# A change to a kernel

A Trainium2 kernel in Tile for eight cores. Each change is traced through the code before it is run; then its result is given, and at the end why.

## The inputs

From the reference program:

~~~python
D_MODEL = 1024
BATCH = 1
SEQ = 1024
DEPTH = 2
GRID_W = 64
CTX_LEN = 256
N_MIXERS = 4
MIX_CONV = 0
MIX_POOL = 1
MIX_MLA = 2
MIX_CHUNK = 3
BRANCH = D_MODEL
EPS = 1e-6
CONV_WIDTH = 31
POOL_WINDOWS = (2, 4, 8, 16)
POOL_GROUP = BRANCH // len(POOL_WINDOWS)
MLA_HEADS = D_MODEL // 128
MLA_NOPE = 128
MLA_ROPE = 64
MLA_V = 128
MLA_Q_RANK = 3 * D_MODEL // 8
MLA_KV_RANK = D_MODEL // 4
MLA_KVC = MLA_KV_RANK + MLA_ROPE
MLA_SCALE = (MLA_NOPE + MLA_ROPE) ** -0.5
ROPE_THETA = 10000.0
Q_BLOCK = 128
CHUNK = 128
CHUNK_GROUPS = 8
CHUNK_GC = BRANCH // CHUNK_GROUPS
kernel_name = 'hybrid_interleaved_diffusion_block'
_drawn_inputs = setup_float32
def setup_float32(seed: int = 0) -> dict:
    key = jax.random.key(0)
    ks = iter(jax.random.split(key, 40))
    def nrm(shape, s):
        return jax.random.normal(next(ks), shape, jnp.float32) * s
    nA, nB, nC, nD = (_n_layers_of(k) for k in range(N_MIXERS))
    D, E = D_MODEL, BRANCH
    HQK = MLA_HEADS * (MLA_NOPE + MLA_ROPE)
    HKV = MLA_HEADS * (MLA_NOPE + MLA_V)
    HV = MLA_HEADS * MLA_V
    return {
        'x': nrm((BATCH, SEQ, D), 1.0),
        'c': nrm((BATCH, D), 1.0),
        'ctx': nrm((BATCH, CTX_LEN, D), 1.0),
        'c_ctx': nrm((D,), 1.0),
        'norm_g': 1.0 + nrm((DEPTH, D), 0.05),
        'w_mod': nrm((DEPTH, D, 3 * D), 0.5 * D ** -0.5),
        'b_mod': nrm((DEPTH, 3 * D), 0.01),
        'cv_w_in': nrm((nA, D, 3 * E), D ** -0.5),
        'cv_dw': nrm((nA, CONV_WIDTH, E), CONV_WIDTH ** -0.5),
        'cv_db': nrm((nA, E), 0.01),
        'cv_ln_g': 1.0 + nrm((nA, E), 0.05),
        'cv_ln_b': nrm((nA, E), 0.01),
        'cv_w_out': nrm((nA, E, D), E ** -0.5),
        'pl_w_in': nrm((nB, D, 2 * E), D ** -0.5),
        'pl_w_grp': nrm((nB, len(POOL_WINDOWS), POOL_GROUP, POOL_GROUP), POOL_GROUP ** -0.5),
        'pl_scale': 1.0 + nrm((nB, E), 0.05),
        'pl_w_out': nrm((nB, E, D), E ** -0.5),
        'ml_w_in': nrm((nC, D, MLA_KVC + MLA_Q_RANK + HV), D ** -0.5),
        'ml_q_norm': 1.0 + nrm((nC, MLA_Q_RANK), 0.05),
        'ml_kv_norm': 1.0 + nrm((nC, MLA_KV_RANK), 0.05),
        'ml_w_uq': nrm((nC, MLA_Q_RANK, HQK), MLA_Q_RANK ** -0.5),
        'ml_w_ukv': nrm((nC, MLA_KV_RANK, HKV), MLA_KV_RANK ** -0.5),
        'ml_nope_norm': 1.0 + nrm((nC, 2, MLA_NOPE), 0.05),
        'ml_rope_norm': 1.0 + nrm((nC, 2, MLA_ROPE), 0.05),
        'ml_w_out': nrm((nC, HV, D), HV ** -0.5),
        'ch_w_in': nrm((nD, D, 3 * E), D ** -0.5),
        'ch_ln_g': 1.0 + nrm((nD, E), 0.05),
        'ch_ln_b': nrm((nD, E), 0.01),
        'ch_w_s': nrm((nD, CHUNK_GROUPS, CHUNK, CHUNK), CHUNK ** -0.5),
        'ch_b_s': 1.0 + nrm((nD, CHUNK, CHUNK_GROUPS), 0.05),
        'ch_w_out': nrm((nD, E, D), E ** -0.5),
    }
def setup_float32(seed=0):
    import zlib
    import numpy as np
    out = dict(_drawn_inputs(seed))
    spreads = {}
    factors = {'norm_g': 3.738,
     'b_mod': 6.801,
     'cv_db': 8.0,
     'cv_ln_g': 8.0,
     'cv_ln_b': 33.185,
     'pl_scale': 6.262}
    for name, (base, spread) in spreads.items():
        noise = np.random.default_rng([zlib.crc32(name.encode()), seed]).standard_normal(out[name].shape)
        drawn = base * np.exp(spread * noise) if base else spread * noise
        out[name] = jnp.asarray(drawn.astype(out[name].dtype))
    for name, factor in factors.items():
        out[name] = (out[name] * factor).astype(out[name].dtype)
    return out
def setup_inputs():
    return {k: jnp.asarray(v).astype(jnp.bfloat16) for k, v in setup_float32(0).items()}
~~~

## The kernel

This version passes the check below.

~~~python
import numpy as np
import ml_dtypes
import concourse.bass as bass
from concourse import mybir
from concourse.libnrt import PhysicalAddress, get_dma_mask_from_physical, logical_to_physical_core_id
BF = mybir.dt.bfloat16
F32 = mybir.dt.float32
ACT = mybir.ActivationFunctionType
ALU = mybir.AluOpType
AX = ("core_a", "core_b", "hbm")
EPS = 1e-6
P = 128
H = 144
def input_shard_spec():
    return {
        "x": (None, AX, None),
        "w_mod": (None, None, AX),
        "b_mod": (None, AX),
        "cv_dw": (None, None, AX),
        "cv_db": (None, AX),
    }
def _consts():
    bf = ml_dtypes.bfloat16
    cm = np.zeros((P, 256), np.float32)
    cm[:, :P] = np.eye(P)
    cm[np.arange(P), P + np.arange(P) % 32] = 1
    L = 1024
    tab = np.zeros((8, P, 544), np.float32)
    for core in range(8):
        t = core * P + np.arange(P)
        for g in range(4):
            h = 1 << g
            tab[core, :, g * P:(g + 1) * P] = 1.0 / (np.minimum(t + h, L) - np.maximum(t - h, 0))
        for w in range(2):
            i = core * P - 8 + 16 * w + np.arange(P)
            tab[core, :, 512 + w] = (i >= 0) & (i < L)
        tab[core, :, 530 + core] = 1
        for i in range(8):
            if core > 0:
                tab[core, (core - 1) * 16 + 8 + i, 514 + i] = 1
            if core < 7:
                tab[core, (core + 1) * 16 + i, 522 + i] = 1
    return cm.astype(bf), tab.reshape(8 * P, 544).astype(bf)
def kernel(tc, ins, outs):
    nc = tc.nc
    out = outs[0]
    cm_np, tab_np = _consts()
    cm_d = nc.inline_tensor(cm_np, name="cmask")
    tab_d = nc.inline_tensor(tab_np, name="ctab")
    G8 = [list(range(8))]
    V, S, T, PL = nc.vector, nc.scalar, nc.tensor, nc.gpsimd
    dma = nc.sync.dma_start
    dma2 = nc.scalar.dma_start
    pools = [tc.tile_pool(name="sb", bufs=1), tc.tile_pool(name="ps", bufs=8, space=bass.MemoryType.PSUM)]
    sb, pp = [p.__enter__() for p in pools]
    def st(shape, dt=BF, name=None, tag=None):
        return sb.tile(shape, dt, name=name, tag=tag or name)
    def ps(dt=F32, name="psb"):
        return pp.tile([P, 512 if dt == F32 else 1024], dt, name=name, tag="ps")
    def after(a, b, sync=False):
        cls = mybir.DependencyClass.Sync if sync else mybir.DependencyClass.NoSync
        tc.add_manual_dep(a.ins, b.ins.name, mybir.DependencyInfo(cls, mybir.DependencyReason.DATA), reason="order")
        return a
    vrc = st([8, P], BF, "vrc")
    vra = st([22, P], BF, "vra")
    cm = st([P, 256], BF, "cm")
    xo = st([P, 1024], BF, "xo")
    wm = [st([P, 8, 384], BF, f"wm{i}") for i in range(2)]
    wmr = [ins["w_mod"][i].rearrange("(k p) n -> p k n", p=P) for i in range(2)]
    dma(out=xo[:], in_=ins["x"][0])
    dma2(out=cm[:], in_=cm_d[:, :])
    dma(out=wm[0][:], in_=wmr[0])
    dma(out=vrc[:], in_=ins["c"][0].rearrange("(k p) -> k p", p=P))
    ident = cm[:, 0:P]
    mask = cm[:, P:P + 32]
    ones = st([P, P], BF, "ones")
    V.memset(ones[:], 1.0)
    onesf = st([P, P], F32, "onesf")
    PL.memset(onesf[:], 1.0)
    nhalf = st([P, 2], F32, "nhalf")
    V.memset(nhalf[:], -0.5)
    warm = st([P, 1], BF, "warm")
    S.activation(warm[:], ones[:, 0:1], ACT.Silu)
    dma(out=vra[0:16, :], in_=ins["norm_g"][:, :].rearrange("a (k p) -> (a k) p", p=P))
    dma(out=vra[16:22, :], in_=ins["b_mod"][:, :].rearrange("a (m p) -> (a m) p", p=P))
    xe = st([16, 1024], BF, "xe")
    pid = nc.sync.partition_id()
    w0 = st([P, 8, 3, P], BF, "w0")
    wi = ins["cv_w_in"][0].rearrange("(k p) n -> p k n", p=P)
    def load_w0(j):
        return dma(out=w0[:, :, j, :], in_=wi[:, :, bass.ds(pid * P + j * 1024, P)])
    load_w0(1)
    dma(out=xe[0:8, :], in_=ins["x"][0, 0:8, :])
    dma(out=xe[8:16, :], in_=ins["x"][0, 120:128, :])
    vrb = st([32, P], BF, "vrb")
    PL.memset(vrb[:], 0.0)
    dwr = st([31, P], BF, "dwr")
    dma(out=dwr[:], in_=ins["cv_dw"][0])
    dma(out=vrb[0:8, :], in_=ins["cv_ln_g"][0].rearrange("(k p) -> k p", p=P))
    dma(out=vrb[8:16, :], in_=ins["cv_ln_b"][0].rearrange("(k p) -> k p", p=P))
    dma(out=vrb[24:25, :], in_=ins["cv_db"][:, :])
    marks = st([P, 16], BF, "marks")
    nmark = [0]
    def mark():
        n = nmark[0]
        nmark[0] += 1
        return after(PL.memset(marks[0:1, n:n + 1], 0.0), cc.last_trigger)
    xg = [st([P, 8, 2, P], BF, f"xg{i}") for i in range(4)]
    modg = [st([P, 8, 3], F32, f"modg{i}") for i in range(2)]
    edg = st([P, 1024], BF, "edg")
    sgr = st([P, 8, H], BF, "sgr")
    yrx = st([P, 8, H + 4], BF, "yrx")
    V.memset(yrx[:], 1.0)
    yr = yrx[:, :, 2:H + 2]
    gtb = st([P, 8, P], BF, "gtb")
    shared = xg + modg + [edg, sgr, yrx, gtb]
    ctx = tc.collective(replica_groups=G8, shared_outs=[t[:] for t in shared], sems=len(shared) + 4)
    cc = ctx.__enter__()
    sem = {id(t): s for t, s in zip(shared, cc.sems)}
    fsem = cc.sems[len(shared):]
    def gather(dst, src, pat):
        inc = cc.remote_dma_broadcast_einops(dst[:], src, remote_sem=sem[id(dst)], repeat=pat)
        cc.wait_inc(sem[id(dst)], inc, acquire=[dst[:]])
        return mark()
    def a2a(dst, src_tile):
        src = src_tile[:]
        src = bass.AP(src.tensor, src.offset, [list(src.ap[0]), [P, 8], [1, H]])
        view = dst[:, :, 2:H + 2] if dst is yrx else dst[:]
        inc = cc.remote_dma_broadcast_einops(view, src, remote_sem=sem[id(dst)],
                                             rearrange="R p S f -> S p R f")
        cc.wait_inc(sem[id(dst)], inc, acquire=[dst[:]])
        return mark()
    def spin(n, src, dep=None, w=512):
        pj = ps(F32, "pj")
        for _ in range(n):
            r = T.matmul(pj[:, 0:w], ident, src, start=True, stop=True)
            if dep is not None:
                after(r, dep)
        return r
    ss2 = st([P, 2], F32, "ss2")
    ssx = st([P, 1], F32, "ssx")
    junk = st([P, 512], BF, "junk")
    junk2 = st([P, 512], BF, "junk2")
    S.activation(junk[:], xo[:, 0:512], ACT.Square, scale=1.0 / 32, accum_out=ss2[:, 0:1])
    V.scalar_tensor_tensor(junk2[:], xo[:, 512:1024], 1.0 / 1024, xo[:, 512:1024], ALU.mult, ALU.mult, accum_out=ss2[:, 1:2])
    rx = st([P, 1], F32, "rx")
    rxo = V.scalar_tensor_tensor(rx[:], ss2[:, 0:1], EPS, ss2[:, 1:2], ALU.add, ALU.add)
    PL.tensor_tensor(rx[:], rx[:], nhalf[:, 0:1], ALU.pow)
    xh = st([P, 1024], BF, "xh")
    xs = st([P, 8, P], BF, "xs")
    xT = st([P, 8, H], BF, "xT")
    tpx = ps(BF, "tpx")
    pch = [None]
    def pc(r):
        if pch[0] is not None:
            after(r, pch[0])
        pch[0] = r
        return r
    def warmup(n, w):
        pj = ps(F32, "pj")
        for _ in range(n):
            pc(T.matmul(pj[:, 0:w], ident, xo[:, 0:w], start=True, stop=True))
    for k in range(8):
        t = T.transpose(tpx[:, k * P:(k + 1) * P], xo[:, k * P:(k + 1) * P], ident)
        if k == 0:
            after(t, rxo, True)
        pc(t)
    warmup(1, 256)
    def prep_x(i):
        c = slice(256 * i, 256 * i + 256)
        V.tensor_scalar(xh[:, c], xo[:, c], rx[:], None, ALU.mult)
        tp = ps(BF, "tp")
        for j in range(2):
            pc(T.transpose(tp[:, j * P:(j + 1) * P], xh[:, (2 * i + j) * P:(2 * i + j + 1) * P], ident))
        return tp
    def send_x(i, tp, dep=None):
        r = (S.copy if i == 1 else V.tensor_copy)(xs[:, 2 * i:2 * i + 2, :].rearrange("p k f -> p (k f)"), tp[:, 0:256])
        if dep is not None:
            after(r, dep, True)
        return gather(xg[i], xs[:, 2 * i:2 * i + 2, :], "R p k f -> S p R k f")
    cp0 = send_x(0, prep_x(0))
    warmup(1, 256)
    tv = ps(BF, "tv")
    pc(T.transpose(tv[:, 0:8], vrc[:, :], ident[0:8, 0:8]))
    vecc = st([P, 8], F32, "vecc")
    V.tensor_copy(vecc[:], tv[:, 0:8])
    tva = ps(BF, "tva")
    pc(T.transpose(tva[:, 0:22], vra[:, :], ident[0:22, 0:22]))
    sc_ = st([P, 8], BF, "silc")
    vec = st([P, 22], F32, "vec")
    V.tensor_copy(vec[:], tva[:, 0:22])
    silc = S.activation(sc_[:], vecc[:], ACT.Silu)
    after(S.copy(xT[:, :, 8:136], tpx[:, :].rearrange("p (k f) -> p k f", k=8)), silc)
    tp1 = prep_x(1)
    tp2 = prep_x(2)
    mods = [st([P, 3], F32, f"mods{i}") for i in range(2)]
    def mod(i, w, dep=None, vdep=None):
        pm = ps(F32, "pm")
        for m in range(3):
            for k in range(8):
                r = T.matmul(pm[:, 32 * m:32 * m + w], wm[i][:, k, m * P:(m + 1) * P], sc_[:, k:k + 1].broadcast_to([P, w]),
                             start=k == 0, stop=k == 7, skip_group_check=True)
                if dep is not None:
                    after(r, dep)
                else:
                    pc(r)
                    if m == 1 and k == 7:
                        pmm1 = r
        if vdep is not None:
            return pm
        m = V.tensor_tensor(mods[i][:], pm[:, 0:96:32], vec[:, 16 + 3 * i:19 + 3 * i], ALU.add)
        gather(modg[i], mods[i][:], "R p m -> S p R m")
        return (r if dep is not None else pmm1), m
    def mod_vec(i, dep=None):
        A = st([P, 8], F32, f"A{i}")
        mg = modg[i][:].rearrange("p r m -> p (r m)")
        a = V.scalar_tensor_tensor(A[:], mg[:, 8:16], 1.0, vec[:, 8 * i:8 + 8 * i], ALU.add, ALU.mult)
        if dep is not None:
            after(a, dep)
        return A, mg[:, 0:8], mg[:, 16:24]
    pmm, modv = mod(0, 24)
    A0, sh0, gt0 = mod_vec(0)
    after(load_w0(0), pmm, True)
    tp3 = prep_x(3)
    send_x(1, tp1, modv)
    send_x(2, tp2, modv)
    cp3 = send_x(3, tp3, modv)
    edgm = gather(edg, xe[:], "R p f -> S (R p) f")
    after(load_w0(2), cp3, True)
    warmup(1, 512)
    pdw = ps(F32, "pdw")
    for p in range(4):
        for j in range(4):
            pc(T.matmul(pdw[32 * p:32 * p + 32, 8 * j:8 * j + 8], dwr[:, 32 * j:32 * j + 32], ident[0:31, p:32:4],
                        start=True, stop=True, tile_position=(0, 32 * p), skip_group_check=True))
    warmup(4, 512)
    lasttp = pch[0]
    after(dma(out=wm[1][:], in_=wmr[1]), cp3, True)
    tab = st([P, 544], BF, "tab")
    vrs = st([1, 1024], BF, "vrs")
    after(dma(out=vrs[:], in_=ins["pl_scale"][:, :]), cp3, True)
    after(dma(out=tab[:], in_=tab_d[bass.ds(pid * P, P), :]), cp3, True)
    sel = tab[:, 514:530]
    wo0 = st([P, 8, 1024], BF, "wo0")
    wo1 = st([P, 8, 1024], BF, "wo1")
    wpl = st([P, 8, 2048], BF, "wpl")
    wgrp = st([P, 4, 2, 256], BF, "wgrp")
    wo0r = ins["cv_w_out"][0].rearrange("(k p) n -> p k n", p=P)
    wo1r = ins["pl_w_out"][0].rearrange("(k p) n -> p k n", p=P)
    wplr = ins["pl_w_in"][0].rearrange("(k p) n -> p k n", p=P)
    for k0, k1 in ((0, 4), (4, 8)):
        after(dma(out=wo0[:, k0:k1, :], in_=wo0r[:, k0:k1, :]), cp3, True)
    sh0b = st([P, 8], BF, "sh0b")
    V.tensor_copy(sh0b[:], sh0)
    w0s = st([P, 3, 8, P], BF, "w0s")
    def scale_w0(j, k0=0, k1=8):
        for k in range(k0, k1):
            w = (PL if j == 2 else V).tensor_scalar(w0s[:, j, k, :], w0[:, k, j, :], A0[:, k:k + 1], None, ALU.mult)
            if j == 2:
                after(w, edgm)
        return w
    bias0 = st([P, 3], F32, "bias0")
    scale_w0(1)
    lasts0 = scale_w0(0)
    pin = [[ps(F32, "pin") for _ in range(2)] for _ in range(2)]
    pl = [lasttp]
    def inproj(j, h, i, kks=(0, 1)):
        for kk in kks:
            k = 2 * i + kk
            pl[0] = after(T.matmul(pin[h][j][:, :], w0s[:, j, k, :], xg[i][:, 4 * h:4 * h + 4, kk, :], start=k == 0, stop=k == 7),
                          pl[0])
        return pl[0]
    pb0 = ps(F32, "pb0")
    def bias_mm(n, j, dep):
        for k in range(8):
            m = T.matmul(pb0[:, n:n + 1], w0[:, k, j, :], sh0b[:, k:k + 1], start=k == 0, stop=k == 7, skip_group_check=True)
            after(m, dep)
        return m
    for h in range(2):
        r = inproj(1, h, 0)
    tvb = ps(BF, "tvb")
    after(T.transpose(tvb[:, 0:32], vrb[:, :], ident[0:32, 0:32]), r)
    pinb = bias_mm(0, 1, r)
    for h in range(2):
        pin0 = inproj(0, h, 0)
    pin1 = bias_mm(2, 0, pin0)
    for j, h, i, kks in ((1, 0, 1, (0, 1)), (0, 0, 1, (0, 1)), (1, 1, 1, (0, 1)), (0, 1, 1, (0, 1)),
                         (1, 0, 2, (0, 1)), (0, 0, 2, (0,)), (1, 0, 3, (0, 1)), (0, 0, 2, (1,)), (0, 0, 3, (0, 1)),
                         (1, 1, 2, (0, 1)), (1, 1, 3, (0, 1)), (0, 1, 2, (0,))):
        lastb1 = inproj(j, h, i, kks)
    V.tensor_scalar(bias0[:, 0:1], pb0[:, 0:1], 0.5, None, ALU.mult)
    V.tensor_copy(bias0[:, 2:3], pb0[:, 2:3])
    vecb = st([P, 32], F32, "vecb")
    V.tensor_copy(vecb[:], tvb[:, 0:32])
    lng, lnb, db = vecb[:, 0:8], vecb[:, 8:16], vecb[:, 24:25]
    dwt = st([P, 4, 8], BF, "dwt")
    S.copy(dwt[:].rearrange("p j q -> p (j q)"), pdw[:, 0:32])
    w4 = st([P, 4, 8, 32], BF, "w4")
    for j in range(4):
        after(V.tensor_tensor(w4[:, j], dwt[:, j, :].unsqueeze(2).broadcast_to([P, 8, 32]),
                              mask.unsqueeze(1).broadcast_to([P, 8, 32]), ALU.mult), lasts0)
    YW = 1024 + 32
    y4 = st([P, 4, YW], BF, "y4")
    PL.memset(y4[:, :, 0:16], 0.0)
    PL.memset(y4[:, :, 1024:YW], 0.0)
    th = st([P, 1024], BF, "th")
    ygp = st([P, 4 + 1024 + 8], BF, "ygp")
    PL.memset(ygp[:, 0:4], 0.0)
    PL.memset(ygp[:, 1028:1036], 0.0)
    sgp = st([P, 1024 + 16], BF, "sgp")
    ycp = st([P, 1024 + 16], BF, "ycp")
    for t in (sgp, ycp):
        PL.memset(t[:, 0:8], 0.0)
        PL.memset(t[:, 1032:1040], 0.0)
    def glu_t(h):
        sl = slice(512 * h, 512 * h + 512)
        return S.activation(th[:, sl], pin[h][1][:, :], ACT.Tanh, scale=0.5, bias=bias0[:, 0:1])
    def glu_p(h):
        sl = slice(512 * h, 512 * h + 512)
        return V.tensor_scalar(th[:, sl], th[:, sl], 1.0, None, ALU.add)
    def glu_d(h, dep):
        sl = slice(512 * h, 512 * h + 512)
        return after(V.scalar_tensor_tensor(ygp[:, 4 + 512 * h:516 + 512 * h], pin[h][0][:, :], bias0[:, 2:3], th[:, sl],
                                            ALU.add, ALU.mult), dep)
    def rep_mm(acc, j, n0, off, n):
        for p in range(4):
            rows = slice(0, P) if n < 512 else slice(32 * j, 32 * j + 32)
            m = T.matmul(acc[32 * p:32 * p + 32, n0:n0 + n], ident[rows, 32 * j:32 * j + 32], ygp[rows, off + p:off + p + n],
                         start=True, stop=True, tile_position=(rows.start, 32 * p), skip_group_check=True)
            after(m, order[0])
        return m
    pgc = {}
    def gmm(h, ks, dep):
        if h not in pgc:
            pgc[h] = ps(F32, "pgc")
        for k in ks:
            m = T.matmul(pgc[h][:, :], w0s[:, 2, k, :], xg[k // 2][:, 4 * h:4 * h + 4, k % 2, :], start=k == 0, stop=k == 7)
            after(m, dep)
        return m
    def gact(h):
        return after(S.activation(sgp[:, 8 + 512 * h:520 + 512 * h], pgc[h][:, :], ACT.Silu, bias=bias0[:, 1:2]), lastcp)
    def evict(h, pys, plan, adep, vdep, mid=None):
        for j in range(4):
            dst = y4[:, j, 12 + 512 * h:524 + 512 * h]
            if plan[j] == "A":
                adep = after(S.copy(dst, pys[j][:, :]), adep)
            else:
                vdep = after(V.tensor_copy(dst, pys[j][:, :]), vdep)
                if mid is not None:
                    vdep, mid = after(mid, vdep), None
        return adep, vdep
    order = [lastb1]
    glu_t(0)
    lastd = glu_d(0, glu_p(0))
    scale_w0(2)
    pys = [ps(F32, "py") for _ in range(4)]
    for j in range(4):
        lastrep = rep_mm(pys[j], j, 0, 1, 512)
    pl[0] = lastrep
    for i, kks in ((2, (1,)), (3, (0, 1))):
        lastab = inproj(0, 1, i, kks)
    bias_mm(1, 2, lastab)
    lasta = glu_t(1)
    lastcp, lastd = evict(0, pys, "AVAV", lasta, lastd, glu_p(1))
    d1 = glu_d(1, lastd)
    order[0] = gmm(0, range(2), lastab)
    for c0, cn in ((0, 480), (480, 272), (752, 272)):
        pc = ps(F32, "pc")
        for q in range(8):
            for j in range(4):
                lastc = T.matmul(pc[32 * j:32 * j + 32, 0:cn], w4[:, j, q, :], y4[:, j, c0 + 4 * q:c0 + 4 * q + cn],
                                 start=q == 0, stop=q == 7, tile_position=(0, 32 * j))
                after(lastc, order[0])
            if c0 == 0 and q == 1:
                order[0] = lastc
                pys = [ps(F32, "py") for _ in range(4)]
                for j in range(4):
                    lastrep = rep_mm(pys[j], j, 0, 513, 512)
                lastcp, lastd = evict(1, pys, "VAVA", lastcp, d1)
                order[0] = lastrep
        if c0 == 0:
            py = ps(F32, "py")
            order[0] = lastc
            for j in range(4):
                order[0] = rep_mm(py, j, 4 * j, 1025, 4)
            lastd = after(V.tensor_copy(y4[:, :, 1036:1040], py[:, 0:16].rearrange("p (j c) -> p j c", j=4)), lastd)
            lastd = after(V.tensor_copy(bias0[:, 1:2], pb0[:, 1:2]), lastd)
        if c0 == 480:
            yev = V.tensor_scalar(ycp[:, 8 + c0:8 + c0 + cn], pc[:, 0:cn], 0.5, db, ALU.mult, ALU.add)
        else:
            S.activation(ycp[:, 8 + c0:8 + c0 + cn], pc[:, 0:cn], ACT.Identity, scale=0.5, bias=db)
    evm = a2a(yrx, ycp)
    gmm(0, range(2, 8), lastc)
    gact(0)
    g1m = gmm(1, range(2), lastc)
    idA, idB = ident, cm[:, 112:128]
    ids = st([P, P], BF, "ids")
    after(V.tensor_scalar(ids[:], ident, 1.0 / 1024, None, ALU.mult), lasts0)
    def diag_of(pq, dst, add):
        V.scalar_tensor_tensor(junk[:, P:H], pq[:, P:H], 1024 * add, ids[:, 112:128], ALU.add, ALU.mult, accum_out=dst[:, 1:2])
        V.scalar_tensor_tensor(junk[:, 0:P], pq[:, 0:P], 1024 * add, ids[:], ALU.add, ALU.mult, accum_out=dst[:, 0:1])
    val = st([P, 2], F32, "val")
    after(V.tensor_copy(val[:], tab[:, 512:514]), yev)
    def spread(col, dt, name, dep=None, vdep=None, adep=None):
        d = st([P, H], dt, name)
        v = V.tensor_scalar(d[:, 0:P], idA, col[:, 0:1], None, ALU.mult)
        if vdep is not None:
            after(v, vdep)
        if adep is None:
            PL.tensor_scalar(d[:, P:H], idB, col[:, 1:2], None, ALU.mult)
        else:
            after(V.tensor_scalar(d[:, P:H], idB, col[:, 1:2], None, ALU.mult), v)
        pb = ps(F32, "pb")
        r = T.matmul(pb[:, 0:H], (ones if dt == BF else onesf)[:], d[:], start=True, stop=True)
        if dep is not None:
            after(r, dep)
        return pb[:, 0:H], r
    pgr = ps(F32, "pgr")
    for r in range(8):
        m = T.matmul(pgr[:, 0:P + 1], yrx[:, r, 2:P + 2], yrx[:, r, 1:P + 2], start=r == 0, stop=r == 7, skip_group_check=True)
        after(m, g1m)
        lastgr = T.matmul(pgr[:, P + 1:H + 2], yrx[:, r, 18:H + 2], yrx[:, r, P + 2:H + 3], start=False, stop=r == 7,
                          skip_group_check=True)
    g1m = gmm(1, range(2, 7), lastgr)
    mu = st([P, 2], F32, "mu")
    m2 = st([P, 2], F32, "m2")
    rs = st([P, 2], F32, "rs")
    V.tensor_scalar(mu[:], pgr[:, 0:H + 2:H + 1], 1.0 / 1024, None, ALU.mult)
    V.scalar_tensor_tensor(m2[:], mu[:], 1.0, mu[:], ALU.mult, ALU.mult)
    diag_of(pgr[:, 1:H + 1], rs, EPS)
    for w in range(2):
        eps = V.tensor_scalar(rs[:, w:w + 1], rs[:, w:w + 1], m2[:, w:w + 1], EPS, ALU.subtract, ALU.max)
    rsp = PL.tensor_tensor(rs[:], rs[:], nhalf[:], ALU.pow)
    pmu, pbm = spread(mu, BF, "dmu", g1m, eps)
    g1m = gmm(1, range(7, 8), pbm)
    mub = st([P, H], BF, "mub")
    mubc = V.tensor_copy(mub[:], pmu)
    u = st([P, 8, H], BF, "u")
    def u_sub(q, E):
        s2 = slice(2 * q, 2 * q + 2)
        return E.tensor_tensor(u[:, s2], yr[:, s2], mub[:].unsqueeze(1).broadcast_to([P, 2, H]), ALU.subtract)
    pm1 = mod(1, 1, g1m, mubc)
    prs, pbr = spread(rs, BF, "drs", None, mubc, yev)
    g1a = gact(1)
    evg = a2a(sgr, sgp)
    after(cc.last_trigger, rsp)
    u_sub(0, V)
    u_sub(1, V)
    after(u_sub(2, PL), evg)
    after(u_sub(3, PL), evg)
    rsb = st([P, H], BF, "rsb")
    rsc = V.tensor_copy(rsb[:], prs)
    ph = ps(F32, "ph")
    for k in range(8):
        m = T.matmul(ph[:, 16 * k:16 * k + 16], edg[:, k * P:(k + 1) * P], sel, start=True, stop=True)
        after(m, pbr)
    plsb = st([P, 1024], BF, "plsb")
    pls = [ps(F32, "pls") for _ in range(2)]
    for hh in range(2):
        m = after(T.matmul(pls[hh][:, :], ones[0:1, :], vrs[:, 512 * hh:512 * hh + 512], start=True, stop=True), m)
    lastsp = spin(2, w0s[:, 0, 0:4, :], m)
    z = st([P, 8, H], BF, "z")
    po = [ps(F32, "po") for _ in range(3)]
    def reg(banks, d, w):
        return banks[d // 3][:, (d % 3) * w:(d % 3 + 1) * w]
    vchain = [rsc]
    achain = [g1a]
    def vc(x):
        vchain[0] = after(x, vchain[0])
        return x
    def ac(x):
        achain[0] = after(x, achain[0])
    def z_mult(q):
        s2 = slice(2 * q, 2 * q + 2)
        if q == 0:
            for k in range(2):
                vc(V.tensor_tensor(u[:, k, :], u[:, k, :], rsb[:], ALU.mult))
        else:
            vc(V.tensor_tensor(u[:, s2], u[:, s2], rsb[:].unsqueeze(1).broadcast_to([P, 2, H]), ALU.mult))
        if q % 2:
            for k in (2 * q, 2 * q + 1):
                if k == 3:
                    z_gate(0, 1)
                vc(V.tensor_scalar(u[:, k, :], u[:, k, :], lng[:, k:k + 1], lnb[:, k:k + 1], ALU.mult, ALU.add))
            ac(S.activation(z[:, s2], u[:, s2], ACT.Silu))
        else:
            for k in (2 * q, 2 * q + 1):
                ac(S.activation(z[:, k, :], u[:, k, :], ACT.Silu, scale=lng[:, k:k + 1], bias=lnb[:, k:k + 1]))
    pok = []
    def z_gate(k0, k1):
        zl = V.tensor_tensor(z[:, k0:k1], z[:, k0:k1], sgr[:, k0:k1], ALU.mult)
        vc(zl)
        kd = [(k, d) for k in range(k0, k1) for d in range(8)]
        if k1 == 8:
            kd = [(k, d) for ds in ((0, 1, 2), (3, 4, 5), (6, 7)) for k in (6, 7) for d in ds]
        for k, d in kd:
            if 1:
                m = T.matmul(reg(po, d, H), wo0[:, k, d * P:(d + 1) * P], z[:, k, :], start=k == 0 and d % 3 == 0, stop=k == 7,
                             skip_group_check=True)
                if pok:
                    after(m, pok[0])
                pok[:] = [m]
        return zl
    z_mult(0)
    vc(V.tensor_tensor(mods[1][:], pm1[:, 0:96:32], vec[:, 19:22], ALU.add))
    gather(modg[1], mods[1][:], "R p m -> S p R m")
    z_mult(1)
    z_gate(1, 2)
    z_mult(2)
    z_gate(2, 4)
    gsel = st([P, 1], F32, "gsel")
    gj = st([P, 8], F32, "gj")
    vc(V.scalar_tensor_tensor(gj[:], modg[1][:].rearrange("p r m -> p (r m)")[:, 16:24], 1.0, tab[:, 530:538],
                              ALU.mult, ALU.mult, accum_out=gsel[:]))
    dgt = st([P, P], BF, "dgt")
    vc(V.tensor_scalar(dgt[:], ident, gsel[:], None, ALU.mult))
    pgt = ps(F32, "pgt")
    after(T.matmul(pgt[:, 0:P], ones[:], dgt[:], start=True, stop=True), pok[0])
    z_mult(3)
    gro = st([P, P], BF, "gro")
    ac(S.copy(gro[:], pgt[:, 0:P]))
    evt = gather(gtb, gro[:], "R p f -> S p R f")
    z_gate(4, 6)
    zl = z_gate(6, 8)
    for h in range(2):
        ac(S.copy(plsb[:, 512 * h:512 * h + 512], pls[h][:, :]))
    A1, sh1, _ = mod_vec(1, zl)
    x1a = st([P, 8, H], BF, "x1a")
    x1n = st([P, 8, P + 4], BF, "x1n")
    after(V.tensor_copy(x1n[:, :, P:P + 1], sh1.unsqueeze(2)), zl)
    ph3 = ph[:, 0:P].rearrange("p (k f) -> p k f", k=8)
    after(V.tensor_copy(xT[:, :, 0:8], ph3[:, :, 0:8]), zl)
    xtc = after(V.tensor_copy(xT[:, :, 136:144], ph3[:, :, 8:16]), zl)
    after(dma(out=wgrp[:], in_=ins["pl_w_grp"][0].rearrange("g (c p) n -> p g c n", p=P)), evm, True)
    for hh, k0, k1, dep in ((0, 0, 1, evm), (0, 1, 2, evm), (0, 2, 3, evm), (0, 3, 4, evg), (0, 4, 8, evg), (1, 0, 1, evg), (1, 1, 4, evt), (1, 4, 6, evt), (1, 6, 8, evt)):
        after(dma(out=wpl[:, k0:k1, 1024 * hh:1024 * hh + 1024], in_=wplr[:, k0:k1, 1024 * hh:1024 * hh + 1024]), dep, True)
    after(dma(out=wo1[:, 4:8, :], in_=wo1r[:, 4:8, :]), evt, True)
    for hh in range(2):
        c5 = slice(512 * hh, 512 * hh + 512)
        after(dma(out=wo1[:, 0:4, c5], in_=wo1r[:, 0:4, c5]), evt, True)
    def wscale(g, E, dep):
        after(E.tensor_tensor(wgrp[:, g], wgrp[:, g], plsb[:, 256 * g:256 * g + 256].unsqueeze(1).broadcast_to([P, 2, 256]),
                              ALU.mult), dep)
    wscale(3, PL, evt)
    wscale(2, PL, evt)
    x1t = st([P, 8, H], BF, "x1t")
    GW = P + 1
    pv = {g: ps(F32, "pv") for g in (1, 3, 2, 0)}
    pr = ps(F32, "pr")
    vch = [pok[0]]
    def vo(m):
        vch[0] = after(m, vch[0])
        return m
    def v_mm(g, ks):
        for k in ks:
            for n in range(2):
                c = 2 * g + n
                lo, hi = 8 - (1 << g), 135 + (1 << g)
                m = T.matmul(pv[g][:, n * H + lo:n * H + hi], wpl[:, k, c * P:(c + 1) * P], x1a[:, k, lo:hi],
                             start=k == 0 and n == 0, stop=k == 7, skip_group_check=True)
                vo(m)
        return m
    for d in range(8):
        V.scalar_tensor_tensor(x1t[:, d, :], reg(po, d, H), gt0[:, d:d + 1], xT[:, d, :], ALU.mult, ALU.add)
        S.activation(x1a[:, d, :], x1t[:, d, :], ACT.Copy, scale=A1[:, d:d + 1])
    def gram1(d):
        x, y = x1t[:, d, 0:P], x1t[:, d, 16:H]
        vo(T.matmul(pr[:, 0:P], x, x, start=d == 0, stop=d == 7, skip_group_check=True))
        vo(T.matmul(pr[:, P:H], y, x1t[:, d, P:H], start=False, stop=d == 7, skip_group_check=True))
    for it in ("0", "1", (1, 0), (3, 0), (2, 0), (0, 0), "2", "3", (1, 1), (3, 1), "4", (2, 1), (0, 1), "5", (1, 2), "6", (3, 2),
               "7", (2, 2), (0, 2)):
        if isinstance(it, str):
            gram1(int(it))
        else:
            v_mm(it[0], (it[1],))
    for g in (1, 3, 2, 0):
        v_mm(g, (3,))
    x1r = st([P, 1024], BF, "x1r")
    r1 = st([P, 2], F32, "r1")
    diag_of(pr, r1, EPS)
    r1m = V.tensor_scalar(r1[:, 1:2], r1[:, 1:2], EPS, None, ALU.max)
    wscale(0, V, r1m)
    wscale(1, V, r1m)
    PL.tensor_tensor(r1[:], r1[:], nhalf[:], ALU.pow)
    dr1 = st([P, H], BF, "dr1")
    V.tensor_scalar(dr1[:, 0:P], idA, r1[:, 0:1], val[:, 0:1], ALU.mult, ALU.mult)
    V.tensor_scalar(dr1[:, P:H], idB, r1[:, 1:2], val[:, 1:2], ALU.mult, ALU.mult)
    v_mm(1, range(4, 8))
    v_mm(3, range(4, 8))
    pb1 = ps(F32, "pb1")
    vo(T.matmul(pb1[:, 0:H], ones[:], dr1[:], start=True, stop=True))
    r1b = st([P, H], BF, "r1b")
    V.tensor_copy(r1b[:], pb1[:, 0:H])
    for g in (2, 0):
        v_mm(g, range(4, 8))
    bias1 = st([P, 8], F32, "bias1")
    sg1 = st([P, 8, P], BF, "sg1")
    vt = st([P, 8, H], BF, "vt")
    vr = st([P, 8, H], BF, "vr")
    s_a = st([P, 8, H], BF, "s_a")
    s_b = st([P, 8, H], BF, "s_b")
    pd = st([P, 8, P], BF, "pd")
    def v_evict(g):
        t2 = slice(2 * g, 2 * g + 2)
        lo, hi = 8 - (1 << g), 135 + (1 << g)
        S.copy(vr[:, t2, lo:hi], pv[g][:, 0:2 * H].rearrange("p (n f) -> p n f", n=2)[:, :, lo:hi])
        V.tensor_tensor(vt[:, t2, lo:hi], vr[:, t2, lo:hi],
                        r1b[:, lo:hi].unsqueeze(1).broadcast_to([P, 2, hi - lo]), ALU.mult)
    def pooled(g):
        t2 = slice(2 * g, 2 * g + 2)
        E = PL if g == 1 else V
        cur, lo, hi, sh = vt, 8 - (1 << g), 135 + (1 << g), 1
        nxt = s_a
        for lev in range(g + 1):
            a = 1 if lev == 0 else sh // 2
            b = 0 if lev == 0 else sh // 2
            lo2, hi2 = lo + a, hi - b
            E.tensor_tensor(nxt[:, t2, lo2:hi2], cur[:, t2, lo2 - a:hi2 - a], cur[:, t2, lo2 + b:hi2 + b], ALU.add)
            cur, nxt = nxt, (s_b if nxt is s_a else s_a)
            lo, hi, sh = lo2, hi2, sh * 2
        E.tensor_tensor(nxt[:, t2, 8:136], cur[:, t2, 8:136],
                        tab[:, g * P:(g + 1) * P].unsqueeze(1).broadcast_to([P, 2, P]), ALU.mult)
        E.tensor_tensor(pd[:, t2], nxt[:, t2, 8:136], vt[:, t2, 8:136], ALU.subtract)
    for hh in range(4):
        s2 = slice(2 * hh, 2 * hh + 2)
        V.tensor_tensor(x1n[:, s2, 0:P], x1a[:, s2, 8:136], r1b[:, 8:136].unsqueeze(1).broadcast_to([P, 2, P]), ALU.mult)
    v_evict(1)
    pooled(1)
    def gate_mm(pq, g, n, dep=None, ks=range(8), solo=True):
        c = 2 * g + n
        for k in ks:
            r = T.matmul(pq[:, n * GW:(n + 1) * GW], wpl[:, k, 1024 + c * P:1024 + (c + 1) * P], x1n[:, k, 0:GW],
                         start=k == 0 and (solo or n == 0), stop=k == 7, skip_group_check=True)
            if dep is not None:
                after(r, dep)
        return r
    def gate_act(pq, g, n0=0, n1=2):
        pq3 = pq[:, 0:2 * GW].rearrange("p (n f) -> p n f", n=2)
        S.copy(bias1[:, 2 * g + n0:2 * g + n1].unsqueeze(2), pq3[:, n0:n1, P:P + 1])
        for n in range(n0, n1):
            c = 2 * g + n
            S.activation(sg1[:, c, :], pq3[:, n, 0:P], ACT.Silu, bias=bias1[:, c:c + 1])
    pqs = [ps(F32, "pq") for _ in range(2)]
    lastq = vch[0]
    for ks in (range(4), range(4, 8)):
        for g in (3, 2):
            for n in range(2):
                lastq = gate_mm(pqs[3 - g], g, n, lastq, ks, False)
            if ks[0]:
                gate_act(pqs[3 - g], g)
    pq = ps(F32, "pq")
    for n in range(2):
        lastq = gate_mm(pq, 1, n, lastq)
    gate_act(pq, 1)
    pq = ps(F32, "pq")
    lastq = gate_mm(pq, 0, 0, lastq)
    pqx = ps(F32, "pq")
    gate_act(pq, 0, 0, 1)
    v_evict(3)
    pooled(3)
    v_evict(2)
    v_evict(0)
    pooled(2)
    pooled(0)
    y1 = st([P, 8, P], BF, "y1")
    def grp(g, dep):
        pw = ps(F32, "pw")
        for n in range(2):
            for c in range(2):
                r = T.matmul(pw[:, n * P:(n + 1) * P], wgrp[:, g, c, n * P:(n + 1) * P], pd[:, 2 * g + c, :],
                             start=c == 0, stop=c == 1, skip_group_check=True)
                after(r, dep)
        for a, b in ((0, 1), (1, 2)) if g == 0 else ((0, 2),):
            t2 = slice(2 * g + a, 2 * g + b)
            V.tensor_tensor(y1[:, t2], pw[:, P * a:P * b].rearrange("p (n f) -> p n f", n=b - a), sg1[:, t2], ALU.mult)
        return r
    lastq = grp(2, grp(3, lastq))
    lastq = gate_mm(pqx, 0, 1, lastq)
    gate_act(pqx, 0, 1, 2)
    lastq = grp(0, grp(1, lastq))
    fs = st([P, 1024], BF, "fs")
    og = st([P, 1024], BF, "og")
    groups = ((0, 1), (2, 3), (4, 5), (6, 7))
    pf = [ps(F32, "pf") for _ in range(4)]
    KA, KB = (6, 7, 4, 5), (2, 3, 0, 1)
    prev = [lastq]
    def out_mm(q, ks):
        c = slice(256 * q, 256 * q + 256)
        for k in ks:
            r = T.matmul(pf[q][:, 0:256], y1[:, k, :], wo1[:, k, c], start=k == 6, stop=k == 1)
            if prev[0] is not None:
                after(r, prev[0])
            prev[0] = r
        if 1 in ks:
            ptr = ps(BF, "ptr")
            for d in (2 * q, 2 * q + 1):
                prev[0] = after(T.transpose(ptr[:, (d % 2) * P:(d % 2 + 1) * P], x1t[:, d, 8:136], ident), prev[0])
            S.copy(x1r[:, c], ptr[:, 0:256])
            o = V.tensor_tensor(og[:, c], pf[q][:, 0:256], gtb[:].rearrange("p r f -> p (r f)")[:, c], ALU.mult)
            if lastf:
                after(o, lastf[-1])
            lastf.append(V.tensor_tensor(fs[:, c], og[:, c], x1r[:, c], ALU.add))
    lastf = []
    out_mm(0, KA + KB)
    out_mm(1, KA + KB)
    out_mm(2, KA + KB)
    out_mm(3, KA + KB)
    orow = out[0].rearrange("(r p) n -> p r n", p=P)
    def slot(q, r0, r1):
        ds = groups[q]
        return xg[min(q, 3)][:, r0:r1, ds[0] % 2:ds[0] % 2 + len(ds)].rearrange("p r k f -> p r (k f)")
    for arm in tc.SwitchCoreId([mybir.EngineType.Pool, mybir.EngineType.SP]):
        me = arm.logical % 8
        base = arm.logical - me
        def phys(r):
            return logical_to_physical_core_id(base + r, arm.node_id_4, trn_type="TRN2")
        masks = [get_dma_mask_from_physical(phys(r), phys(0)) for r in range(8)]
        pa = PhysicalAddress.from_phys(phys(0), node_id=arm.node_id_4)
        for q, ds in enumerate(groups):
            c = slice(P * ds[0], P * (ds[-1] + 1))
            if me:
                cc.remote_dma(slot(q, me, me + 1)[:, 0], fs[:, c], remote_sem=fsem[q],
                              pid=pa.pnc, routing_id=pa.rid, dma_engine_mask=masks[me])
            else:
                cc.wait_inc(fsem[q], sum(bin(m).count("1") for m in masks[1:]), acquire=[slot(q, 0, 8)])
        if not me:
            def own(c):
                dma(out=out[0, 0:P, c], in_=fs[:, c])
            def others(q):
                ds = groups[q]
                dma(out=orow[:, 1:8, P * ds[0]:P * (ds[-1] + 1)], in_=slot(q, 1, 8))
            own(slice(0, 512))
            others(0)
            others(1)
            own(slice(512, 1024))
            others(2)
            others(3)
    ctx.__exit__(None, None, None)
    for p in reversed(pools):
        p.__exit__(None, None, None)
~~~

## The check

Each version is built for the chip and then run in the instruction-level simulator with its race detector on. The run must end, and the outputs must be finite and agree with the reference within bounds. A version can fail by a data race, a semaphore race, a deadlock, NaN or inf, wrong values, a read of memory that it has not written, or a refusal by the build. The simulator fills memory that was never written with NaN and refuses most reads of bytes that still belong to an earlier tile. Tile gives a tile its slot at its first write; tiles of one tag take their slots in the order in which the code first writes them, while other ready work may be reordered; a deadlock over slots is found when the kernel is built. The race detector takes semaphore waits and drains, with what follows from them, as order. Queue order serves between TensorE's matmuls and transposes, except in the row-tile case below; on another engine it does not order a compute instruction's write after an earlier compute instruction's read, whatever the distance. It also counts as data races, when nothing orders them, two engines on one PSUM bank and 32-partition quadrant, reads included; two matmuls from different row tiles of one tiling mode into one bank and quadrant; and two Pool instructions in which different Q7 cores both read or both write the same 16 partitions, the cores being counted from each operand's start partition. A wait on an engine's compute instruction covers its earlier compute instructions. Most reads of SBUF or PSUM bytes last written under another tensor's name are refused, padding included.

## Change 1, to the kernel above

~~~diff
--- before.py
+++ after.py
@@ -87,8 +87,8 @@
     pid = nc.sync.partition_id()
     w0 = st([P, 8, 3, P], BF, "w0")
     wi = ins["cv_w_in"][0].rearrange("(k p) n -> p k n", p=P)
-    def load_w0(j):
-        return dma(out=w0[:, :, j, :], in_=wi[:, :, bass.ds(pid * P + j * 1024, P)])
+    def load_w0(j, k0=0, k1=8):
+        return dma(out=w0[:, k0:k1, j, :], in_=wi[:, k0:k1, bass.ds(pid * P + j * 1024, P)])
     load_w0(1)
     dma(out=xe[0:8, :], in_=ins["x"][0, 0:8, :])
     dma(out=xe[8:16, :], in_=ins["x"][0, 120:128, :])
@@ -220,12 +220,12 @@
         return A, mg[:, 0:8], mg[:, 16:24]
     pmm, modv = mod(0, 24)
     A0, sh0, gt0 = mod_vec(0)
-    after(load_w0(0), pmm, True)
+    after(load_w0(0, 0, 4), pmm, True)
     tp3 = prep_x(3)
     send_x(1, tp1, modv)
     send_x(2, tp2, modv)
     cp3 = send_x(3, tp3, modv)
-    edgm = gather(edg, xe[:], "R p f -> S (R p) f")
+    after(load_w0(0, 4, 8), cp3, True)
     after(load_w0(2), cp3, True)
     warmup(1, 512)
     pdw = ps(F32, "pdw")
@@ -233,7 +233,7 @@
         for j in range(4):
             pc(T.matmul(pdw[32 * p:32 * p + 32, 8 * j:8 * j + 8], dwr[:, 32 * j:32 * j + 32], ident[0:31, p:32:4],
                         start=True, stop=True, tile_position=(0, 32 * p), skip_group_check=True))
-    warmup(4, 512)
+    warmup(2, 512)
     lasttp = pch[0]
     after(dma(out=wm[1][:], in_=wmr[1]), cp3, True)
     tab = st([P, 544], BF, "tab")
@@ -261,7 +261,17 @@
         return w
     bias0 = st([P, 3], F32, "bias0")
     scale_w0(1)
-    lasts0 = scale_w0(0)
+    lasts0 = scale_w0(0, 0, 4)
+    dwt = st([P, 4, 8], BF, "dwt")
+    S.copy(dwt[:].rearrange("p j q -> p (j q)"), pdw[:, 0:32])
+    w4 = st([P, 4, 8, 32], BF, "w4")
+    for j in range(4):
+        w4l = after(V.tensor_tensor(w4[:, j], dwt[:, j, :].unsqueeze(2).broadcast_to([P, 8, 32]),
+                                    mask.unsqueeze(1).broadcast_to([P, 8, 32]), ALU.mult), lasts0)
+    edgm = gather(edg, xe[:], "R p f -> S (R p) f")
+    after(cc.last_trigger, w4l, True)
+    for k in range(4, 8):
+        after(scale_w0(0, k, k + 1), w4l)
     pin = [[ps(F32, "pin") for _ in range(2)] for _ in range(2)]
     pl = [lasttp]
     def inproj(j, h, i, kks=(0, 1)):
@@ -283,22 +293,16 @@
     pinb = bias_mm(0, 1, r)
     for h in range(2):
         pin0 = inproj(0, h, 0)
-    pin1 = bias_mm(2, 0, pin0)
-    for j, h, i, kks in ((1, 0, 1, (0, 1)), (0, 0, 1, (0, 1)), (1, 1, 1, (0, 1)), (0, 1, 1, (0, 1)),
-                         (1, 0, 2, (0, 1)), (0, 0, 2, (0,)), (1, 0, 3, (0, 1)), (0, 0, 2, (1,)), (0, 0, 3, (0, 1)),
-                         (1, 1, 2, (0, 1)), (1, 1, 3, (0, 1)), (0, 1, 2, (0,))):
-        lastb1 = inproj(j, h, i, kks)
+    for j, h, i in ((1, 0, 1), (1, 1, 1), (0, 0, 1), (0, 1, 1), (1, 0, 2), (1, 1, 2), (1, 0, 3), (1, 1, 3)):
+        lastb1 = inproj(j, h, i)
+    pl[0] = bias_mm(2, 0, lastb1)
+    for j, h, i in ((0, 0, 2), (0, 0, 3), (0, 1, 2)):
+        lastb1 = inproj(j, h, i)
     V.tensor_scalar(bias0[:, 0:1], pb0[:, 0:1], 0.5, None, ALU.mult)
     V.tensor_copy(bias0[:, 2:3], pb0[:, 2:3])
     vecb = st([P, 32], F32, "vecb")
     V.tensor_copy(vecb[:], tvb[:, 0:32])
     lng, lnb, db = vecb[:, 0:8], vecb[:, 8:16], vecb[:, 24:25]
-    dwt = st([P, 4, 8], BF, "dwt")
-    S.copy(dwt[:].rearrange("p j q -> p (j q)"), pdw[:, 0:32])
-    w4 = st([P, 4, 8, 32], BF, "w4")
-    for j in range(4):
-        after(V.tensor_tensor(w4[:, j], dwt[:, j, :].unsqueeze(2).broadcast_to([P, 8, 32]),
-                              mask.unsqueeze(1).broadcast_to([P, 8, 32]), ALU.mult), lasts0)
     YW = 1024 + 32
     y4 = st([P, 4, YW], BF, "y4")
     PL.memset(y4[:, :, 0:16], 0.0)
@@ -339,53 +343,54 @@
         return m
     def gact(h):
         return after(S.activation(sgp[:, 8 + 512 * h:520 + 512 * h], pgc[h][:, :], ACT.Silu, bias=bias0[:, 1:2]), lastcp)
-    def evict(h, pys, plan, adep, vdep, mid=None):
-        for j in range(4):
-            dst = y4[:, j, 12 + 512 * h:524 + 512 * h]
-            if plan[j] == "A":
-                adep = after(S.copy(dst, pys[j][:, :]), adep)
+    def evict(h, pys, plan, adep, vdep):
+        for e, j, a, b in plan:
+            dst = y4[:, j, 12 + 512 * h + a:12 + 512 * h + b]
+            if e == "A":
+                adep = after(S.copy(dst, pys[j][:, a:b]), adep)
             else:
-                vdep = after(V.tensor_copy(dst, pys[j][:, :]), vdep)
-                if mid is not None:
-                    vdep, mid = after(mid, vdep), None
+                vdep = after(V.tensor_copy(dst, pys[j][:, a:b]), vdep)
         return adep, vdep
     order = [lastb1]
     glu_t(0)
-    lastd = glu_d(0, glu_p(0))
+    lasta = glu_t(1)
+    t0 = glu_p(0)
+    lastd = glu_d(0, after(glu_p(1), t0))
     scale_w0(2)
     pys = [ps(F32, "py") for _ in range(4)]
     for j in range(4):
         lastrep = rep_mm(pys[j], j, 0, 1, 512)
     pl[0] = lastrep
-    for i, kks in ((2, (1,)), (3, (0, 1))):
-        lastab = inproj(0, 1, i, kks)
+    lastab = inproj(0, 1, 3)
     bias_mm(1, 2, lastab)
-    lasta = glu_t(1)
-    lastcp, lastd = evict(0, pys, "AVAV", lasta, lastd, glu_p(1))
+    lo = [("A", 0, 0, 268), ("V", 1, 0, 268), ("A", 2, 0, 268), ("V", 3, 0, 268)]
+    hi = [(e, j, 268, 512) for e, j, _, _ in lo]
+    lastcp, lastd = evict(0, pys, lo, lasta, lastd)
     d1 = glu_d(1, lastd)
+    lastcp, lastd = evict(0, pys, hi, lastcp, d1)
     order[0] = gmm(0, range(2), lastab)
-    for c0, cn in ((0, 480), (480, 272), (752, 272)):
+    for c0, cn in ((0, 240), (240, 240), (480, 272), (752, 272)):
         pc = ps(F32, "pc")
         for q in range(8):
             for j in range(4):
                 lastc = T.matmul(pc[32 * j:32 * j + 32, 0:cn], w4[:, j, q, :], y4[:, j, c0 + 4 * q:c0 + 4 * q + cn],
                                  start=q == 0, stop=q == 7, tile_position=(0, 32 * j))
                 after(lastc, order[0])
-            if c0 == 0 and q == 1:
-                order[0] = lastc
-                pys = [ps(F32, "py") for _ in range(4)]
-                for j in range(4):
-                    lastrep = rep_mm(pys[j], j, 0, 513, 512)
-                lastcp, lastd = evict(1, pys, "VAVA", lastcp, d1)
-                order[0] = lastrep
         if c0 == 0:
+            order[0] = lastc
+            pys = [ps(F32, "py") for _ in range(4)]
+            for j in range(4):
+                lastrep = rep_mm(pys[j], j, 0, 513, 512)
+            lastcp, lastd = evict(1, pys, [("V", 0, 0, 512), ("A", 1, 0, 512), ("V", 2, 0, 512), ("A", 3, 0, 512)], lastcp, lastd)
+            order[0] = lastrep
+        if c0 == 240:
             py = ps(F32, "py")
             order[0] = lastc
             for j in range(4):
                 order[0] = rep_mm(py, j, 4 * j, 1025, 4)
             lastd = after(V.tensor_copy(y4[:, :, 1036:1040], py[:, 0:16].rearrange("p (j c) -> p j c", j=4)), lastd)
             lastd = after(V.tensor_copy(bias0[:, 1:2], pb0[:, 1:2]), lastd)
-        if c0 == 480:
+        if c0 in (240, 480):
             yev = V.tensor_scalar(ycp[:, 8 + c0:8 + c0 + cn], pc[:, 0:cn], 0.5, db, ALU.mult, ALU.add)
         else:
             S.activation(ycp[:, 8 + c0:8 + c0 + cn], pc[:, 0:cn], ACT.Identity, scale=0.5, bias=db)
~~~

### Trace

1. The hunks, in order.
 a. `load_w0(j, k0=0, k1=8)` loads a k range of `w0`.
 b. The j=0 load is split: k 0..3 after `pmm`, k 4..7 after `cp3`. The `edg` gather leaves this place.
 c. `warmup(4, 512)` becomes `warmup(2, 512)`.
 d. `scale_w0(0)` is split around `dwt`/`w4`. The `edg` gather is now here, and its trigger gets a Sync edge on `w4l`.
 e. The in-projection order changes: `bias_mm(2, 0, ...)` is later and halves of i are no longer split. The old `dwt`/`w4` block goes.
 f. `evict` takes column ranges. `glu_t(1)` and `glu_p(1)` move ahead of `glu_d(0)`.
 g. The conv piece 0..480 becomes 240 + 240, and `ycp` eviction engines change. PSUM tag "ps" (8 banks) is touched throughout.

2. Hunk a/b: who writes `w0[:, k, 0, :]`? Slices `0:4` and `4:8` on both `w0` and `wi` have equal shapes [P, 4, P] and cover k 0..7. Readers are `scale_w0(0, ...)` and `bias_mm(2, 0, ...)`, both later in code, so Tile tracks them on the load. The second load waits for `cp3`, the Pool mark behind the last x gather's trigger, which needs nothing from k 4..7. The number of gathers is unchanged, so the marks stay inside 16 columns.

3. Hunk d, closures: `scale_w0` names `edgm`, which is now assigned later. Do the calls `scale_w0(1)` and `scale_w0(0, 0, 4)` touch it? Only under `if j == 2`, and `scale_w0(2)` comes after the assignment. No unbound name.

4. Hunk d, cycle: the `edg` trigger waits for `w4l`. `w4l` follows `lasts0` (k=3 of j=0), which needs `A0`, hence `modg[0]`, whose trigger is earlier in the code. `w4` also needs `dwt`, an ACT copy of `pdw`, whose matmuls sit on the TensorE chain after `prep_x(3)` and one warmup. None of those reads `edg` or a later Pool result. Pool work that follows `edgm`, `scale_w0(2)`, is first needed by `gmm(0, range(2), lastab)`. The dependency graph runs one way on all eight cores, and peers behave alike.

5. Can the later `edg` send mix semaphores or trample a buffer? It keeps its own entry `sem[id(edg)]`. `xe` is written only by its two loads, and `edg` is read only in `ph`. Its place in code among gathers is still after the x sends and before `a2a(yrx, ycp)`. Whether descriptor preparation is tied to triggers is in the collective library, not printed. `yrx` still waits for `ycp`, produced by matmuls that read `w4`, so it cannot be sent before `w4l`. The order stays implied by data only up to that point, and the trigger pair itself is on one Pool queue.

6. `dwt` and `w4` moved up: sources are `pdw` (all 16 tiled matmuls precede), and `mask` in `cm`. `pdw[:, 0:32]` is filled for p=0..3, j=0..3. The tail `scale_w0(0, k, k+1)` for k=4..7 follows `w4l` on VectorE, and `w0s` j=0 is complete for all k before it is used by `inproj`.

7. Hunk e, accumulation by hand. j=1: h0 has i=0,1,2,3 and h1 has i=0,1,2,3. j=0: h0 has i=0,1,2,3; h1 has 0,1,2 and then `inproj(0, 1, 3)` after the replicas. Each of 4 banks gets k=0..7 once, start at k=0 first and stop at k=7 last, each group alone in its bank.

8. `pb0` holds columns 0, 2 and 1, each group with its own start. The Trainium skill's PSUM page says a first matmul clears bits over the whole bank, not data, so a finished column is kept. Column 0 ends before column 2 begins, and column 1 begins after the two VectorE reads, which Tile's bank tracking orders. `bias0[:, 0:1]` is written before `glu_t(0)`, without a loop back to TensorE.

9. Hunk f: is `pin[1][1]` complete when `glu_t(1)` reads it? (1,1,3) precedes `bias_mm(2, ...)`, so yes. VectorE order is `glu_p(0)`, `glu_p(1)`, `glu_d(0)`, `lo` evictions, `glu_d(1)`, `hi` evictions. `glu_d(1)` needs `inproj(0, 1, 3)`, chained only after `lastrep`, and the replicas need only `glu_d(0)`. No cycle.

10. `evict(0)`: `lo` writes y4 columns 12..279, `hi` 280..523; banks 0 and 2 are read by ACT only, 1 and 3 by VectorE only, so no bank is shared by two engines. `evict(1)` writes 524..1035; the tail copy writes 1036..1039; memsets cover 0..15 and 1024..1055 earlier in code, so data wins.

11. Conv reads: c0=0 reads 0..267; c0=240 reads 240..507; c0=480 reads 480..779; c0=752 reads 752..1051. The first two need only `evict(0)`, the third needs `evict(1)`, the last the tail too. All writers stand before their reader in the code. Is any y4 byte written after an earlier conv piece that should have read it? `evict(1)` starts at 524, above 507. No.

12. PSUM slots. At the first `pc`: `pb0`, `pin[1][0]`, four `py`, `pgc[0]`, `pc` = 8 at most. The four h=1 `py` need old `py` banks, freed by `hi`, which waits for `d1` and not for the new tiles. Then `pb0`, `pgc[0]`, `pc(0)`, four `py` = 7, and `pc(240)` is the eighth. The single `py` takes what the ycp activation of piece 0 or `evict(1)` frees; neither needs that `py`. The later pieces follow the same way, and `pb0` is freed by the `bias0[:, 1:2]` copy after c0=240.

13. Row tiles: `rep_mm` with n=512 uses row tile 32j into its own bank `pys[j]`; a bank returns to another tile only after its eviction read. `py` with n=4 uses all rows. No two row tiles meet in one bank unordered.

14. Hunk g: `ycp` columns 8..247 (ACT), 248..487 and 488..759 (VectorE), 760..1031 (ACT), total 1024. `yev` ends as the 480 piece, and its later use on the `val` copy is an order edge. `lo` and `hi` as outer names do not reach `v_mm`, `v_evict` or `pooled`, which assign their own.

15. Weighing: no fault found. The riskiest new access is conv piece c0=0 reading y4 up to 267, closed by `lo` ending at 279; next is the `edg` trigger's wait on `w4l`, closed by step 4. The residual risk is in unprinted collective code and in slot scheduling. The forecast is a pass.

Verdict before the run: it passes the check (chance of passing: 86 in 100).

### Result

The version passed the check.

## Why change 1 passed

A near version read memory that it had not written, or went out of bounds:

~~~text
concourse.bass_interp.WorkerFailure: Worker process crashed during simulation: 1 (exit code 1), 2 (exit code 1), 3 (exit code 1), 4 (exit code 1), 5 (exit code 1), 6 (exit code 1), 7 (exit code 1), 8 (exit code 1)
Worker 1 raised RuntimeError: Attempt to read data for sbuf tensor w0s_288 (id: 51) accessed memory that's uninitialized
(The other workers' errors are in this exception's `raised`, and on stderr.)
~~~

From that version to this one:

~~~diff
--- before.py
+++ after.py
@@ -263,4 +263,14 @@
     scale_w0(1)
     lasts0 = scale_w0(0, 0, 4)
+    dwt = st([P, 4, 8], BF, "dwt")
+    S.copy(dwt[:].rearrange("p j q -> p (j q)"), pdw[:, 0:32])
+    w4 = st([P, 4, 8, 32], BF, "w4")
+    for j in range(4):
+        w4l = after(V.tensor_tensor(w4[:, j], dwt[:, j, :].unsqueeze(2).broadcast_to([P, 8, 32]),
+                                    mask.unsqueeze(1).broadcast_to([P, 8, 32]), ALU.mult), lasts0)
+    edgm = gather(edg, xe[:], "R p f -> S (R p) f")
+    after(cc.last_trigger, w4l, True)
+    for k in range(4, 8):
+        after(scale_w0(0, k, k + 1), w4l)
     pin = [[ps(F32, "pin") for _ in range(2)] for _ in range(2)]
     pl = [lasttp]
@@ -290,18 +300,8 @@
         lastb1 = inproj(j, h, i)
     V.tensor_scalar(bias0[:, 0:1], pb0[:, 0:1], 0.5, None, ALU.mult)
+    V.tensor_copy(bias0[:, 2:3], pb0[:, 2:3])
     vecb = st([P, 32], F32, "vecb")
     V.tensor_copy(vecb[:], tvb[:, 0:32])
     lng, lnb, db = vecb[:, 0:8], vecb[:, 8:16], vecb[:, 24:25]
-    dwt = st([P, 4, 8], BF, "dwt")
-    S.copy(dwt[:].rearrange("p j q -> p (j q)"), pdw[:, 0:32])
-    w4 = st([P, 4, 8, 32], BF, "w4")
-    for j in range(4):
-        w4l = after(V.tensor_tensor(w4[:, j], dwt[:, j, :].unsqueeze(2).broadcast_to([P, 8, 32]),
-                                    mask.unsqueeze(1).broadcast_to([P, 8, 32]), ALU.mult), lasts0)
-    edgm = gather(edg, xe[:], "R p f -> S (R p) f")
-    after(cc.last_trigger, w4l, True)
-    ba = V.tensor_copy(bias0[:, 2:3], pb0[:, 2:3])
-    for k in range(4, 8):
-        after(scale_w0(0, k, k + 1), w4l)
     YW = 1024 + 32
     y4 = st([P, 4, YW], BF, "y4")
~~~

The change could most easily break at the second half of the j=0 weights. `lasts0 = scale_w0(0, 0, 4)` fills only k 0..3 of `w0s[:, 0]`. The rest comes from `after(scale_w0(0, k, k + 1), w4l)` in `for k in range(4, 8):`. `inproj(0, 0, 2)` computes `k = 2 * i + kk` and so reads `w0s[:, 0, 4, :]` and `w0s[:, 0, 5, :]`; i=3 reads 6 and 7. The loop stands above `pin = [[...` and every `inproj` call, so each of those reads has a writer before it in the code and waits for that writer.

The near version had the same loop after the in-projections, below `ba = V.tensor_copy(bias0[:, 2:3], pb0[:, 2:3])`. Its matmuls `inproj(0, 0, 2)`, `inproj(0, 0, 3)` and `inproj(0, 1, 2)`, over k 4..7 of j=0, were then recorded with no earlier writer; only `inproj(0, 1, 3)` stood after the loop. The message names `w0s_288` as uninitialized. The first such read is likely k=4 in `inproj(0, 0, 2)`, since the message gives no slice.

The rule is that a dependency runs from a write to reads later in the code, and a plain matmul's read of unwritten memory, such as that of `w0s` here, is refused. The refusal comes from the check and is confirmed by the message. `w4l` is the last `w4` multiply: it waits for `lasts0` and for the ScalarE copy into `dwt`, not for the projections, so moving the loop up closes no cycle.

On a chip. No chip run of this version is shown, and a pass in the simulator leaves that open.

The trace in hindsight. The forecast was right. Step 6 decided it: "`w0s` j=0 is complete for all k before it is used by `inproj`", which is exactly what the near version lacked. Recounted, the k coverage, the y4 ranges (0..267, 240..507, 480..779, 752..1051), the 1024 `ycp` columns and the bank count in step 12 hold. Step 15 ranked conv piece c0=0 and the `edg` trigger as the riskiest accesses and did not name the moved `w0s` writes. Step 5 rested on unprinted collective code. The pass settles, for the simulator, its doubt about the later `edg` trigger and step 15's doubt about slot scheduling.

To carry over. When a producer loop is split into k ranges and part of it is moved, list for each k the first reader in code order and check that the writer of that same k stands above it. An order edge such as the one on `w4l` does not supply that.
